# A change to a kernel

A Trainium2 kernel in Tile. Each change is traced through the code before it is run; then its result is given, and at the end why.

## The inputs

From the reference program:

~~~python
D_MODEL = 1024
BATCH = 1
SEQ = 512
DEPTH = 2
CHUNK = 64
EPS = 1e-6
HEAD_DIM = 64
ATTN_WIDTH = D_MODEL // 2
ATTN_HEADS = ATTN_WIDTH // HEAD_DIM
ROPE_DIM = HEAD_DIM // 4
ROPE_THETA = 500000.0
IDX_HEADS = 4
IDX_DIM = 64
IDX_SCALE = (IDX_DIM ** -0.5) * (IDX_HEADS ** -0.5)
TOPK_MAX = 256
QBLOCK = 64
CONV_WIDTH = D_MODEL // 2
CONV_GROUPS = 8
CONV_K = 3
N_BRANCH = 2
MLP_HIDDEN = 4 * D_MODEL
PROJ_SIZES = (ATTN_WIDTH, ATTN_WIDTH, ATTN_WIDTH, IDX_HEADS * IDX_DIM, IDX_DIM, IDX_HEADS,
              CONV_WIDTH, CONV_WIDTH, CONV_WIDTH, N_BRANCH * D_MODEL)
IN_COLS = sum(PROJ_SIZES)
DEPTH_2 = 1
ATTN_WIDTH_2 = D_MODEL // 2
ATTN_HEAD_DIM = 64
N_ATTN_HEADS = ATTN_WIDTH_2 // ATTN_HEAD_DIM
MLSTM_WIDTH = D_MODEL - ATTN_WIDTH_2
N_MLSTM_HEADS = 4
MLSTM_HEAD_DIM = MLSTM_WIDTH // N_MLSTM_HEADS
MLSTM_CHUNK = 64
CONV_WIDTH_2 = 4
DILATED_PATTERNS = ((128, 1), (512, 4), (2048, 16))
ATTN_BLOCK = 128
ATTN_SCALE = ATTN_HEAD_DIM ** -0.5
N_MOD = 6
def setup_inputs(seed=0):
    out = dict(first_inputs(seed))
    for name, value in second_inputs(seed + 1).items():
        if name != "x":
            out[name + "_2"] = value
    return out
def setup_inputs(seed=0):
    import zlib
    import numpy as np
    out = dict(_drawn_inputs(seed))
    spreads = {}
    factors = {'g_mix_2': 5.21,
     'b_conv_2': 64.0,
     'b_igate_2': 64.0,
     'q_norm_g_2': 8.0,
     'k_norm_g_2': 8.0,
     'mlstm_norm_g_2': 22.047,
     'g_ffn_2': 11.193}
    for name, (base, spread) in spreads.items():
        noise = np.random.default_rng([zlib.crc32(name.encode()), seed]).standard_normal(out[name].shape)
        drawn = base * np.exp(spread * noise) if base else spread * noise
        out[name] = __import__('jax').numpy.asarray(drawn.astype(out[name].dtype))
    for name, factor in factors.items():
        out[name] = (out[name] * factor).astype(out[name].dtype)
    return out
~~~

## The kernel

This version passes the check below. Parts that the changes do not touch are left out, as marked.

~~~python
import math
from collections import deque
from contextlib import ExitStack
import concourse.bass as bass
import concourse.tile as tile
from concourse import mybir
from concourse._compat import with_exitstack
F32 = mybir.dt.float32
F32R = mybir.dt.float32r
AF = mybir.ActivationFunctionType
ALU = mybir.AluOpType
PSUM = bass.MemoryType.PSUM
P = 128
T = 512
D = 1024
NT = T // P
KT = D // P
EPS = 1e-6
NEG = -1.0e30
INADM = -3.0e38
TAKEN = -3.3e38
TAKEN_CUT = -3.2e38
FF2 = 2816
C_NMIX, C_NMLP, C_NFIN, C_GMIX, C_GFFN = 0, 16, 32, 40, 48
# ... lines 25 to 27 left out
C_QG, C_KG = 120, 121
C_MG = 122
C_BADA = 126
C_GB = 174
C_C = 175
NCOLS = 183
K_ID, K_ONE, K_M0, K_RC, K_RS = 0, 128, 256, 384, 896
K_RES = 1408
K_DB = 1408
K_TRI, K_TRM, K_S32, K_O32 = 1920, 2048, 2176, 2208
K_SQ, K_SN = 2432, 2944
NCONST = 3456
class Prog:
    def __init__(self, split, ahead):
        self.items = []
        self.split = split
        self.ahead = ahead
    def run(self):
# ... lines 46 to 51 left out
        for kind, pay in self.items:
            if kind == "unit":
                while nxt < len(units) and nxt <= cur + self.ahead:
                    self.split(units[nxt])
                    nxt += 1
                cur += 1
                credit += rate
                while credit >= 1.0:
                    credit -= 1.0
                    if bg:
# ... lines 62 to 68 left out
            elif kind == "drain":
                while bg:
                    bg.popleft()()
def interleave(a, b):
# ... lines 73 to 75 left out
    for i, x in enumerate(a):
        out.extend(x)
        while j < nb and (j + 1) * na <= (i + 1) * nb:
            out.extend(b[j])
            j += 1
    while j < nb:
        out.extend(b[j])
        j += 1
    return out
@with_exitstack
def blocks_kernel(ctx: ExitStack, tc: tile.TileContext, a: dict, out: bass.AP, stop=None):
    nc = tc.nc
    dve, act, pe = nc.vector, nc.scalar, nc.tensor
    cp = ctx.enter_context(tc.tile_pool(name="cp", bufs=1))
    xp = ctx.enter_context(tc.tile_pool(name="xp", bufs=1))
    gp = ctx.enter_context(tc.tile_pool(name="gp", bufs=60))
    bp = ctx.enter_context(tc.tile_pool(name="bp", bufs=1))
    rawp = ctx.enter_context(tc.tile_pool(name="rawp", bufs=3))
    whp = ctx.enter_context(tc.tile_pool(name="whp", bufs=4))
    sp = ctx.enter_context(tc.tile_pool(name="sp", bufs=4))
    mmp = ctx.enter_context(tc.tile_pool(name="mmp", bufs=4, space=PSUM))
    atp = ctx.enter_context(tc.tile_pool(name="atp", bufs=3, space=PSUM))
    otp = ctx.enter_context(tc.tile_pool(name="otp", bufs=1, space=PSUM))
    uid = [0]
    def nm(s):
        uid[0] += 1
        return f"{s}_{uid[0]}"
    def slot(dt=F32, w=T):
        return gp.tile([P, w], dt, tag="g", name=nm("g"))
    def mmbank():
        return mmp.tile([P, T], F32, tag="mm", name=nm("mm"))
    def atbank():
        return atp.tile([P, T], F32, tag="at", name=nm("at"))
    def small(w, tag):
        return sp.tile([P, w], F32, tag=tag, name=nm(tag))
    cols = cp.tile([P, NCOLS], F32, name="cols")
    kon = cp.tile([P, K_RES], F32, name="kon")
    epsc = cp.tile([P, 1], F32, name="epsc")
    modc = cp.tile([P, 48], F32, name="modc")
    dve.memset(epsc, EPS)
    ident = kon[:, K_ID : K_ID + P]
    ones = kon[:, K_ONE : K_ONE + P]
    mask0 = kon[:, K_M0 : K_M0 + P]
    def col(c):
        return cols[:, c : c + 1]
    x = [xp.tile([P, T], F32, name=f"x{j}") for j in range(KT)]
    raws = {}
    def fetch(chunk):
        W, r0, kt, c0, cw = chunk
        raw = rawp.tile([P, kt, cw], F32, tag="raw", name=nm("raw"))
        nc.sync.dma_start(raw, W[r0 : r0 + kt * P, c0 : c0 + cw].rearrange("(k p) c -> p k c", p=P))
        return raw
    def split(u):
        chunk, k0, kn, cc0, ccn = u["src"]
        if id(chunk) not in raws:
            raws[id(chunk)] = fetch(chunk)
        raw = raws[id(chunk)][:, k0 : k0 + kn, cc0 : cc0 + ccn]
        hi = whp.tile([P, kn, ccn], F32R, tag="wh", name=nm("wh"))
        lo = whp.tile([P, kn, ccn], F32R, tag="wl", name=nm("wl"))
        act.copy(hi, raw)
        dve.tensor_sub(lo, raw, hi.bitcast(F32))
        u["hi"], u["lo"] = hi, lo
    prog = Prog(split, 2)
    I = prog.items
    def chunk(W, r0, kt, c0, cw):
        return [W, r0, kt, c0, cw]
    def halves(ch):
        us = []
        for c in range(0, ch[4], 256):
            us.append({"src": (ch, 0, ch[2], c, min(256, ch[4] - c))})
        return us
    def linear(W, row0, kts, c0, widths, xs, evac, parts_=1):
        pieces = []
        bank = {}
        total = sum(kts)
        cw = sum(widths)
        TW = T // parts_
        steps = []
        kbase = 0
        for kt in kts:
            ch = chunk(W, row0 + kbase * P, kt, c0, cw)
            us = halves(ch)
            steps.append((kbase, kt, us))
            kbase += kt
        for part in range(parts_):
            cs = slice(part * TW, (part + 1) * TW)
            for kbase, kt, us in steps:
                for u in us:
                    u0, un = u["src"][3], u["src"][4]
                    first = part == 0
                    off = 0
                    for j, w in enumerate(widths):
                        o = off - u0
                        off += w
                        if not 0 <= o < un:
                            continue
                        def emit(u=u, j=j, o=o, w=w, kb=kbase, kt=kt, cs=cs):
                            if kb == 0:
                                bank[j] = mmbank()
                            ps = bank[j][:w, :TW]
                            for k in range(kt):
                                hi, lo = xs(kb + k)
                                wh = u["hi"][:, k, o : o + w]
                                wl = u["lo"][:, k, o : o + w]
                                st = kb + k == 0
                                en = kb + k == total - 1
                                pe.matmul(ps, wh, hi[:, cs], start=st, stop=False)
                                pe.matmul(ps, wh, lo[:, cs], start=False, stop=False)
                                pe.matmul(ps, wl, hi[:, cs], start=False, stop=en)
                            if kb + kt == total:
                                evac(j, bank.pop(j)[:, :TW], cs)
                        pieces.append(([("unit", u)] if first else []) + [("do", emit)])
                        first = False
        return pieces
    def linear_tok(W, c0, xs, evac):
        pieces = []
        bank = {}
        for s in range(2):
            ch = chunk(W, s * 4 * P, 4, c0, 512)
            for h in range(2):
                u = {"src": (ch, 2 * h, 2, 0, 512)}
                for i in range(NT):
                    def emit(u=u, i=i, kb=4 * s + 2 * h):
                        if kb == 0:
                            bank[i] = mmbank()
                        ps = bank[i]
                        for k in range(2):
                            hi, lo = xs(kb + k)
                            xh = hi[:, i * P : (i + 1) * P]
                            xl = lo[:, i * P : (i + 1) * P]
                            wh = u["hi"][:, k, :]
                            wl = u["lo"][:, k, :]
                            pe.matmul(ps, xh, wh, start=kb + k == 0, stop=False)
                            pe.matmul(ps, xl, wh, start=False, stop=False)
                            pe.matmul(ps, xh, wl, start=False, stop=kb + k == KT - 1)
                        if kb + 2 == KT:
                            evac(i, bank.pop(i), slice(0, T))
                    pieces.append(([("unit", u)] if i == 0 else []) + [("do", emit)])
        return pieces
    def add(pieces):
        for p in pieces:
            I.extend(p)
    def do(f):
        I.append(("do", f))
    def flat(pieces):
        return [it for p in pieces for it in p]
    S = {}
    def hilo(src):
        hi = slot(F32R)
        lo = slot(F32R)
        act.copy(hi, src)
        dve.tensor_sub(lo, src, hi.bitcast(F32))
        return hi, lo
    def prep(key, j, gcol):
        hi = slot(F32R)
        lo = slot(F32R)
        act.activation(hi, x[j], AF.Copy, scale=gcol)
        dve.scalar_tensor_tensor(lo, x[j], gcol, hi.bitcast(F32), op0=ALU.mult, op1=ALU.subtract)
        S[key, j] = (hi, lo)
        square(key, j)
    def square(key, j, scale=1.0, cs=slice(0, T)):
        if j == 0:
            if (key, "ss") not in S:
                S[key, "ss"] = slot()
            act.activation(S[key, "ss"][:, cs], x[j][:, cs], AF.Square, scale=scale)
        else:
            sq = slot()
            act.activation(sq[:, cs], x[j][:, cs], AF.Square, scale=scale)
            dve.tensor_add(S[key, "ss"][:, cs], S[key, "ss"][:, cs], sq[:, cs])
    def rstd(key):
        ps = atbank()
        pe.matmul(ps, ones, S[key, "ss"], start=True, stop=True)
        sd = slot()
        act.activation(sd, ps, AF.Sqrt, bias=epsc, scale=1.0 / D)
        rs = slot()
        dve.reciprocal(rs, sd)
        S[key, "rs"] = rs
    SWAP = [(i + 8) % 16 if i < 16 else i for i in range(32)]
    def rope(ps, rows, outs):
        sh = slot()
        t = slot()
        dve.stream_shuffle(sh[:rows], ps[:rows], SWAP)
        dve.tensor_mul(t[:rows], ps[:rows], S["Cr"][:rows])
        dve.tensor_mul(sh[:rows], sh[:rows], S["Sr"][:rows])
        for o in outs:
            dve.tensor_add(o, t[:rows], sh[:rows])
    def attn_unit(pair, i, stacks, V, bias, O):
        st = {}
        W = (i + 1) * P
        def scores():
            qs, ql, ks = stacks[pair]
            WM = max(W, 2 * P)
            for hh in range(2):
                r = slice(64 * hh, 64 * hh + 64)
                ps = atbank()
                pe.matmul(ps[:, :WM], qs[hh][:, i * P : (i + 1) * P], ks[hh][:, :WM], start=True, stop=False)
                pe.matmul(ps[:, :WM], ql[r, i * P : (i + 1) * P], ks[hh][r, :WM], start=False, stop=True)
                s = slot()
                nmax = small(1, "nm")
                dve.tensor_tensor_reduce(
                    s[:, :W], ps[:, :W], bias(i), scale=-0.125, scalar=3.0e38,
                    op0=ALU.add, op1=ALU.min, accum_out=nmax,
                )
                den = small(1, "den")
                S["exp"] = act.activation(s[:, :W], s[:, :W], AF.Exp, bias=nmax, scale=-1.0, accum_out=den)
                rec = small(1, "rec")
                dve.reciprocal(rec, den)
                act.activation(s[:, :W], s[:, :W], AF.Copy, scale=rec)
                st[hh] = s
        def transp():
            for hh in range(2):
                ps = atbank()
                s = st.pop(hh)
                for j in range(i + 1):
                    pe.transpose(ps[:, j * P : (j + 1) * P], s[:, j * P : (j + 1) * P], ident)
                pt = slot()
                if hh == 0:
                    dve.tensor_copy(pt[:, :W], ps[:, :W])
                else:
                    act.copy(pt[:, :W], ps[:, :W])
                st["T", hh] = pt
        def product():
            if i == 0:
                S["ops"] = otp.tile([P, T], F32, tag="ot", name=nm("ot"))
            ops = S["ops"]
            for j in range(i + 1):
                for hh in range(2):
                    h = 2 * pair + hh
                    pe.matmul(
                        ops[64 * hh : 64 * hh + 64, i * P : (i + 1) * P],
                        V(j)[:, 64 * h : 64 * h + 64],
                        st["T", hh][:, j * P : (j + 1) * P],
                        start=j == 0,
                        stop=j == i,
                    )
            st.pop(("T", 0))
            st.pop(("T", 1))
            if i == NT - 1:
                O[pair] = hilo(ops)
                stacks.pop(pair)
        return scores, transp, product
    def parts(q32, k32):
        qs = [slot(F32R), slot(F32R)]
        ks = [slot(F32R), slot(F32R)]
        ql = slot(F32R)
        for hh in range(2):
            r = slice(64 * hh, 64 * hh + 64)
            o = slice(64 - 64 * hh, 128 - 64 * hh)
            act.copy(ks[hh][r], k32[r])
            act.copy(qs[hh][r], q32[r])
            dve.tensor_sub(ks[hh][o], k32[r], ks[hh][r].bitcast(F32))
            act.copy(qs[hh][o], q32[r])
            dve.tensor_sub(ql[r], q32[r], qs[hh][r].bitcast(F32))
        return qs, ql, ks
    def attn_pieces(q, k, V, bias, O):
        stacks = {}
        def stack(pair):
            def f():
                stacks[pair] = parts(q.pop(pair), k.pop(pair))
            return ("do", f)
        us = [attn_unit(a_, i, stacks, V, bias, O) for a_ in range(4) for i in range(NT)]
        n = len(us)
        pieces = []
        I.append(stack(0))
        for t in range(n + 2):
            p = []
            if t < n and t % NT == 1 and t // NT < 3:
                p.append(stack(t // NT + 1))
            if t < n:
                p.append(("do", us[t][0]))
            if 1 <= t <= n:
                p.append(("do", us[t - 1][1]))
            if t >= 2:
                p.append(("do", us[t - 2][2]))
            for it in p:
                pieces.append([it])
        return pieces
    def dma_in():
        nc.sync.dma_start(cols, a["cols"])
        for j in range(4):
            nc.sync.dma_start(x[j], a["xT"][j * P : (j + 1) * P, :])
        raws[id(first_chunk[0])] = fetch(first_chunk[0])
        for j in range(4, KT):
            nc.sync.dma_start(x[j], a["xT"][j * P : (j + 1) * P, :])
        nc.sync.dma_start(kon, a["const"][:, :K_RES])
        for j in range(KT):
            prep("n", j, col(C_NMIX + j))
    first_chunk = []
    def sqrt_table():
        with tc.issue_after(S["act"].ins):
            act.activation(small(1, "nm"), epsc, AF.Sqrt)
    def layer1(l, nextprep):
        W = a["w_in"][l]
        key = ("mix", l)
        def xs(k):
            return S["n", k]
        iq = {}
        iwc = {}
        def evA(j, ps, cs):
            if j < 2:
                t = slot()
                rope(ps, P, [t])
                ql = slot(F32R)
                for hh in range(2):
                    qs = slot(F32R)
                    r = slice(64 * hh, 64 * hh + 64)
                    o = slice(64 - 64 * hh, 128 - 64 * hh)
                    act.copy(qs[r], t[r])
                    act.copy(qs[o], t[r])
                    dve.tensor_sub(ql[r], t[r], qs[r].bitcast(F32))
                    iq[2 * j + hh] = (qs, ql)
            else:
                t = slot()
                rope(ps, 64, [t[0:64, :]])
                for hh in range(2):
                    ks = slot(F32R)
                    r = slice(64 * hh, 64 * hh + 64)
                    o = slice(64 - 64 * hh, 128 - 64 * hh)
                    act.copy(ks[r], t[0:64])
                    iq["k", hh] = ks
                    dve.tensor_sub(ks[o], t[0:64], iq["k", 0][0:64].bitcast(F32))
                iw = slot()
                dve.tensor_mul(iw[0:4, :], ps[64:68, :], S["n", "rs"][64:68, :])
                iq["w"] = iw
        def norm():
            rstd("n")
            rs = S["n", "rs"]
            Cr, Sr, rs2 = slot(), slot(), slot()
            dve.tensor_mul(Cr, kon[:, K_RC : K_RC + T], rs)
            dve.tensor_mul(Sr, kon[:, K_RS : K_RS + T], rs)
            S["Cr"], S["Sr"] = Cr, Sr
        def norm2():
            rs = S["n", "rs"]
            rs2 = slot()
            dve.tensor_mul(rs2, rs, rs)
            S["rs2"] = rs2
            rcol = small(NT, "rcol")
            for i in range(NT):
                junk = small(P, "junk")
                dve.scalar_tensor_tensor(
                    junk, rs[:, i * P : (i + 1) * P], 1.0, ident,
                    op0=ALU.mult, op1=ALU.mult, accum_out=rcol[:, i : i + 1],
                )
            S["rcol"] = rcol
        gA = linear(W, 0, [4, 4], 1536, [P, P, 68], xs, evA)
        if l == 0:
            first_chunk.append(gA[0][0][1]["src"][0])
            do(dma_in)
        add(gA[:3])
        do(norm)
        add(gA[3:])
        do(norm2)
        q, k, V = {}, {}, {}
        def evq(j, ps, cs):
            q[j] = slot()
            rope(ps, P, [q[j]])
        def evk(j, ps, cs):
            k[j] = slot()
            rope(ps, P, [k[j]])
        acc = {}
        biasr = {}
        def iwcols():
            ps = atbank()
            for i in range(NT):
                pe.transpose(ps[:, 4 * i : 4 * i + 4], iq["w"][0:4, i * P : (i + 1) * P], ident[0:4, 0:4])
            c = small(4 * NT, "iwc")
            act.activation(c, ps[:, : 4 * NT], AF.Copy, scale=1.0 / 16.0)
            iwc[0] = c
            iq.pop("w")
        def iscore(i, h):
            def f():
                W_ = (i + 1) * P
                r = slice(64 * (h % 2), 64 * (h % 2) + 64)
                ps = atbank()
                qs, ql = iq[h]
                ks = iq["k", h % 2]
                pe.matmul(ps[:, :W_], qs[:, i * P : (i + 1) * P], ks[:, :W_], start=True, stop=False)
                pe.matmul(ps[:, :W_], ql[r, i * P : (i + 1) * P], ks[r, :W_], start=False, stop=True)
                wc = iwc[0][:, 4 * i + h : 4 * i + h + 1]
                if h == 0:
                    acc[i] = slot()
                    dve.tensor_scalar(acc[i][:, :W_], ps[:, :W_], 0.0, wc, op0=ALU.max, op1=ALU.mult)
                else:
                    t = slot()
                    act.activation(t[:, :W_], ps[:, :W_], AF.Relu)
                    dve.scalar_tensor_tensor(acc[i][:, :W_], t[:, :W_], wc, acc[i][:, :W_], op0=ALU.mult, op1=ALU.add)
                if h == 3:
                    dve.memset(acc[i][0:64, W_ - 64 : W_], INADM)
                if h == 3 and i == NT - 1:
                    iq.clear()
            return f
        def topk(i, r):
            def f():
                W_ = (i + 1) * P
                m8 = small(8, "m8")
                dve.max(m8, acc[i][:, :W_])
                dve.match_replace(acc[i][:, :W_], m8, acc[i][:, :W_], TAKEN)
                if r == 15:
                    if i == 1:
                        biasr[0] = bp.tile([P, 1152], F32, tag="bias", name=nm("bias"))
                    o = {1: 0, 2: 256, 3: 640}[i]
                    dve.tensor_scalar(biasr[0][:, o : o + W_], acc.pop(i)[:, :W_], TAKEN_CUT, NEG, op0=ALU.is_gt, op1=ALU.mult)
                    biasr[i] = biasr[0][:, o : o + W_]
            return f
        gq = linear(W, 0, [4, 4], 0, [P] * 4, xs, evq)
        gk = linear(W, 0, [4, 4], 512, [P] * 4, xs, evk)
        add(gq[:2])
        do(iwcols)
        I.append(("rate", 2.0))
        I.append(("bg", [iscore(i, h) for i in (1, 2, 3) for h in range(4)]))
        I.append(("bg", [topk(i, r) for i in (1, 2, 3) for r in range(16)]))
        add(gq[2:])
        add(gk)
        def evv(i, ps, cs):
            V[i] = slot()
            act.activation(V[i], ps, AF.Copy, scale=S["rcol"][:, i : i + 1])
        add(linear_tok(W, 1024, xs, evv))
        cc, cv, ycv = {}, {}, {}
        def evC(j, ps, cs):
            cc[j] = slot()
            act.copy(cc[j], ps)
        def evH(j, ps, cs):
            t = cc.pop(j)
            dve.tensor_mul(t, ps, t)
            dve.tensor_mul(t, t, S["rs2"])
            y = slot()
            w = [col(C_CW1 + 12 * l + 4 * n + j) for n in range(3)]
            act.activation(y, t, AF.Copy, scale=w[2])
            dve.scalar_tensor_tensor(y[:, 1:], t[:, : T - 1], w[1], y[:, 1:], op0=ALU.mult, op1=ALU.add)
            dve.scalar_tensor_tensor(y[:, 2:], t[:, : T - 2], w[0], y[:, 2:], op0=ALU.mult, op1=ALU.add)
            cv[j] = y
        def evB(j, ps, cs):
            t = cv.pop(j)
            dve.tensor_mul(t, ps, t)
            dve.tensor_mul(t, t, S["n", "rs"])
            ycv[j] = hilo(t)
        add(linear(W, 0, [4, 4], 2372, [P] * 4, xs, evC))
        add(linear(W, 0, [4, 4], 2884, [P] * 4, xs, evH))
        add(linear(W, 0, [4, 4], 1860, [P] * 4, xs, evB))
        g1, g0 = {}, {}
        def evg1(g):
            def f(j, ps, cs):
                t = slot()
                dve.tensor_mul(t, ps, S["n", "rs"])
                act.activation(t, t, AF.Sigmoid)
                g1[4 * g + j] = t
            return f
        def evyc(g):
            def f(j, ps, cs):
                t = g1[4 * g + j]
                dve.tensor_mul(t, ps, t)
            return f
        def evg0(g):
            def f(j, ps, cs):
                t = slot()
                dve.tensor_mul(t, ps, S["n", "rs"])
                g0[4 * g + j] = t
            return f
        for g in range(2):
            add(linear(W, 0, [4, 4], 4420 + 512 * g, [P] * 4, xs, evg1(g)))
        for g in range(2):
            add(linear(a["w_conv_out"][l], 0, [4], 512 * g, [P] * 4, lambda k: ycv[k], evyc(g)))
        I.append(("drain", None))
        do(ycv.clear)
        O = {}
        def bias(i):
            return mask0 if i == 0 else biasr[i]
        g0p = []
        for g in range(2):
            g0p += linear(W, 0, [4, 4], 3396 + 512 * g, [P] * 4, xs, evg0(g))
        at = attn_pieces(q, k, lambda j: V[j], bias, O)
        I.extend(interleave(at, g0p))
        def sig0():
            with tc.issue_after(S["exp"].ins):
                for j in range(KT):
                    act.activation(g0[j], g0[j], AF.Sigmoid)
            for d in (q, k, V, biasr):
                d.clear()
            for j in range(KT):
                S.pop(("n", j))
        do(sig0)
        m = {}
        def evao(g):
            def f(j, ps, cs):
                j = 4 * g + j
                t = g0.pop(j)
                dve.tensor_mul(t, ps, t)
                dve.tensor_add(t, t, g1.pop(j))
                m[j] = hilo(t)
            return f
        for g in range(2):
            add(linear(a["w_attn_out"][l], 0, [4], 512 * g, [P] * 4, lambda k: O[k], evao(g)))
        do(O.clear)
        def evmix(g):
            def f(j, ps, cs):
                j = 4 * g + j
                dve.tensor_add(x[j], ps, x[j])
                prep("n", j, col(C_NMLP + 8 * l + j))
            return f
        for g in range(2):
            add(linear(a["w_mix_out"][l], 0, [4, 4], 512 * g, [P] * 4, lambda k: m[k], evmix(g)))
        do(m.clear)
        hid = {}
        def evup(c, g):
            def f(j, ps, cs):
                r = slot()
                dve.scalar_tensor_tensor(r, ps, 0.0, S["n", "rs"], op0=ALU.max, op1=ALU.mult)
                S["act"] = act.activation(r, r, AF.Square)
                hid[c, 4 * g + j] = hilo(r)
            return f
        def evdn(c, g):
            def f(j, ps, cs):
                j = 4 * g + j
                dve.tensor_add(x[j][:, cs], ps, x[j][:, cs])
                if c == 3:
                    nextprep(j, cs)
            return f
        def up(c):
            p = []
            for g in range(2):
                p += linear(a["w_mlp_up"][l], 0, [4, 4], 1024 * c + 512 * g, [P] * 4, xs, evup(c, g))
            return p
        def down(c):
            p = []
            for g in range(2):
                p += linear(a["w_mlp_down"][l], 1024 * c, [4, 4], 512 * g, [P] * 4, lambda k: hid[c, k], evdn(c, g),
                            parts_=2 if l == 1 and c == 3 and g == 1 else 1)
            def free():
                for k in range(KT):
                    hid.pop((c, k))
            p.append([("do", free)])
            return p
        def freen():
            for j in range(KT):
                S.pop(("n", j))
        u0 = up(0)
        add(u0[:2])
        do(lambda: rstd("n"))
        if l == 1:
            do(ada_start)
            I.append(("rate", 0.8))
            I.append(("bg", [ada(n) for n in range(48)] + [ada_end]))
        add(u0[2:])
        add(up(1))
        add(down(0))
        add(up(2))
        add(down(1))
        add(up(3))
        do(freen)
        add(down(2))
        I.append(("drain", None))
        if l == 1:
            do(sqrt_table)
        add(down(3))
    modp = cp.tile([P, 2, 48], F32, name="modp")
    def ada_start():
        for n in range(2):
            cb = slot()
            nc.gpsimd.dma_start(cb, a["cb"][:, T * n : T * (n + 1)])
            act.activation(cb, cb, AF.Silu)
            S["cb", n] = cb
    def ada(n):
        def f():
            for n2 in range(2):
                w = slot()
                nc.gpsimd.dma_start(w, a["w_ada"][n * P : (n + 1) * P, T * n2 : T * (n2 + 1)])
                dve.scalar_tensor_tensor(
                    w, w, 1.0, S["cb", n2], op0=ALU.mult, op1=ALU.mult, accum_out=modp[:, n2, n : n + 1]
                )
        return f
    gm = cp.tile([P, KT], F32, name="gm")
    gf = cp.tile([P, KT], F32, name="gf")
    def ada_end():
        S.pop(("cb", 0))
        S.pop(("cb", 1))
        dve.tensor_add(modc, modp[:, 0, :], modp[:, 1, :])
        dve.tensor_add(modc, modc, cols[:, C_BADA : C_BADA + 48])
        dve.scalar_tensor_tensor(gm, modc[:, 8:16], 1.0, cols[:, C_GMIX : C_GMIX + 8], op0=ALU.add, op1=ALU.mult)
        dve.tensor_mul(gm, gm, cols[:, C_NFIN : C_NFIN + 8])
        dve.scalar_tensor_tensor(gf, modc[:, 32:40], 1.0, cols[:, C_GFFN : C_GFFN + 8], op0=ALU.add, op1=ALU.mult)
    SH_M, GT_M, SH_F, GT_F = 0, 16, 24, 40
    def colsum(keys, cs):
        ps = atbank()
        i0, n = cs.start // P, (cs.stop - cs.start) // P
        for m, key in enumerate(keys):
            for i in range(n):
                c = n * m + i
                pe.matmul(ps[:, c : c + 1], S[key, "ss"][:, (i0 + i) * P : (i0 + i + 1) * P], ones[:, 0:1], start=True, stop=True)
            if cs.stop == T:
                S.pop((key, "ss"))
        return ps, n
    def spread(c, n):
        d = slot()
        for i in range(n):
            dve.tensor_scalar(d[:, i * P : (i + 1) * P], ident, c[:, i : i + 1], None, op0=ALU.mult)
        ps = atbank()
        pe.matmul(ps[:, : n * P], ones, d[:, : n * P], start=True, stop=True)
        return ps[:, : n * P]
    def hnorm(key, bank, g, sh, cs, js=range(KT)):
        js = list(js)
        ts = {}
        def scaled(j):
            t = ts[j] = slot()
            dve.scalar_tensor_tensor(t[:, cs], x[j][:, cs], g[:, j : j + 1], bank, op0=ALU.mult, op1=ALU.mult)
# ... lines 680 to 691 left out
    def norm_parts(bank, g, sh, cs):
        if cs.start == 0:
            hnorm("h", bank, g, sh, cs, range(4))
            S["rest"] = lambda: hnorm("h", bank, g, sh, cs, range(4, KT))
        else:
            S.pop("rest")()
            hnorm("h", bank, g, sh, cs)
    def fin_sq(j, cs):
        square("f1", j, cs=cs)
        square("f2", j, scale=col(C_NFIN + j), cs=cs)
        if j == KT - 1 and cs.start == 0:
            fin(slice(0, T // 2))
    def fin(cs):
        ps, n = colsum(["f1", "f2"], cs)
        v, r12 = small(NT, "n4"), small(NT, "n4")
        r1 = small(NT, "n4")
        dve.tensor_scalar(v[:, :n], ps[:, 0:n], EPS / D, EPS * EPS, op0=ALU.mult, op1=ALU.add)
        dve.scalar_tensor_tensor(v[:, :n], ps[:, n : 2 * n], 1.0 / D, v[:, :n], op0=ALU.mult, op1=ALU.add)
        act.activation(r12[:, :n], v[:, :n], AF.Sqrt)
        dve.reciprocal(r12[:, :n], r12[:, :n])
        act.activation(r1[:, :n], ps[:, 0:n], AF.Sqrt, bias=epsc, scale=1.0 / D)
        norm_parts(spread(r12, n), gm, SH_M, cs)
        S["r1", cs.start] = r1
    def fin_x(cs):
        n = (cs.stop - cs.start) // P
        r1 = S.pop(("r1", cs.start))
        dve.reciprocal(r1[:, :n], r1[:, :n])
        b1 = spread(r1, n)
        for j in range(KT):
            dve.scalar_tensor_tensor(x[j][:, cs], x[j][:, cs], col(C_NFIN + j), b1, op0=ALU.mult, op1=ALU.mult)
    def ffn_norm(cs):
        ps, n = colsum(["n2"], cs)
        r = small(NT, "n4")
        act.activation(r[:, :n], ps[:, 0:n], AF.Sqrt, bias=epsc, scale=1.0 / D)
        dve.reciprocal(r[:, :n], r[:, :n])
        norm_parts(spread(r, n), gf, SH_F, cs)
    def block2():
        W = a["w_in_2"]
        def xs(k):
            return S["h", k]
        C2 = {}
        def consts2():
            for n, (o, w) in {"db": (K_DB, T), "misc": (K_TRI, 2 * P + 64), "sq": (K_SQ, T), "sn": (K_SN, T)}.items():
                C2[n] = slot()
                nc.gpsimd.dma_start(C2[n][:, :w], a["const"][:, o : o + w])
            for n in ("sq", "sn"):
                r = slot(F32R)
                act.copy(r, C2[n])
                C2[n] = r
            C2["tri"] = C2["misc"][:, 0:P]
            C2["trm"] = C2["misc"][:, P : 2 * P]
            C2["s32"] = C2["misc"][:, 2 * P : 2 * P + 32]
            C2["o32"] = C2["misc"][:, 2 * P + 32 : 2 * P + 64]
        q, k, V, sq = {}, {}, {}, {}
        def evqk(d):
            def f(j, ps, cs):
                if cs.start == 0:
                    d[j], sq[j] = slot(), slot()
                act.copy(d[j][:, cs], ps)
                act.activation(sq[j][:, cs], ps, AF.Square)
            return f
        def select(ps, sel, t):
            pe.matmul(ps, sel, t[0], start=True, stop=False)
            pe.matmul(ps, sel, t[1], start=False, stop=True)
        def qk1(nm_):
            def f():
                ps = atbank()
                for j in range(4):
                    pe.matmul(ps[32 * j : 32 * j + 32, :], C2["s32"], sq.pop(j), start=True, stop=True, tile_position=(0, 32 * j))
                t = slot()
                act.activation(t, ps, AF.Sqrt, bias=epsc, scale=1.0 / 64)
                dve.reciprocal(t, t)
                S[nm_] = hilo(t)
            return f
        def qk2(nm_, d, gc):
            def f():
                t = S.pop(nm_)
                for j in range(4):
                    ps = atbank()
                    select(ps, C2["sq"][:, P * j : P * (j + 1)], t)
                    dve.scalar_tensor_tensor(d[j], d[j], col(gc), ps, op0=ALU.mult, op1=ALU.mult)
            return f
        do(consts2)
        ga = linear(W, 0, [4, 4], 0, [P] * 4, xs, evqk(q), parts_=2)
        do(lambda: fin(slice(T // 2, T)))
        add(ga)
        do(lambda: fin_x(slice(0, T // 2)))
        do(lambda: fin_x(slice(T // 2, T)))
        gk = linear(W, 0, [4, 4], 512, [P] * 4, xs, evqk(k))
        add(gk[:2])
        do(qk1("rq"))
# ... lines 783 to 785 left out
        def evv(d):
            def f(i, ps, cs):
                d[i] = slot()
                act.copy(d[i], ps)
            return f
        gv = linear_tok(W, 1024, xs, evv(V))
        add(gv[:2])
        do(qk1("rk"))
# ... lines 794 to 796 left out
        G = {}
        def evG(j, ps, cs):
            t = slot()
            act.activation(t[:8, :], ps[:8, :], AF.Identity, bias=cols[:8, C_GB : C_GB + 1])
            G["r"] = t
        add(linear(W, 0, [4, 4], 3584, [8], xs, evG))
        def gates1():
            ps = atbank()
# ... lines 805 to 807 left out
            gt = bp.tile([P, NT, 8], F32, tag="gt", name="gt")
            dve.tensor_copy(gt, ps[:, : 8 * NT].rearrange("p (i g) -> p i g", g=8))
            z = gt[:, :, 4:8]
            u = bp.tile([P, NT, 4], F32, tag="gu", name="gu")
            v = bp.tile([P, NT, 4], F32, tag="gv", name="gv")
            w = bp.tile([P, NT, 4], F32, tag="gw", name="gw")
            lf = bp.tile([P, NT, 4], F32, tag="lf", name="lf")
# ... lines 815 to 827 left out
        def gates2():
# ... lines 829 to 832 left out
            bt = bp.tile([P, 2, NT, 4], F32, tag="bt", name="bt")
            dve.tensor_copy(bt.rearrange("p n i h -> p (n i h)"), ps[:, 0:32])
            ab = bp.tile([P, NT, NT, 4], F32, tag="ab", name="ab")
# ... lines 836 to 848 left out
        def gates3():
# ... lines 850 to 859 left out
            N = slot()
# ... lines 861 to 871 left out
        def evconv(d, base):
            def f(j, ps, cs):
                c = slot()
                act.copy(c, ps)
                y = slot()
                w = [col(C_CW2 + 8 * n + base + j) for n in range(4)]
                act.activation(y, c, AF.Identity, scale=w[3], bias=col(C_CB2 + base + j))
                for n in range(3):
                    s = 3 - n
                    dve.scalar_tensor_tensor(y[:, s:], c[:, : T - s], w[n], y[:, s:], op0=ALU.mult, op1=ALU.add)
                d[j] = y
            return f
        def evog(j, ps, cs):
            og[j] = slot()
            act.copy(og[j], ps)
        O = {}
        db = lambda i: C2["db"][:, (3 - i) * P : T]
        pieces = linear(W, 0, [4, 4], 1536, [P] * 4, xs, evconv(qm, 0))
        pieces[2] = pieces[2] + [("do", gates1)]
        pieces[6] = pieces[6] + [("do", gates2)]
        pk = linear(W, 0, [4, 4], 2048, [P] * 4, xs, evconv(km, 4))
        pk[4] = pk[4] + [("do", gates3)]
        pieces += pk
        pieces += linear_tok(W, 2560, xs, evv(vm))
        I.extend(interleave(attn_pieces(q, k, lambda j: V[j], db, O), pieces))
        def post_attn():
            for d in (q, k, V):
                d.clear()
            with tc.issue_after(S["exp"].ins):
                for j in range(4):
                    for d in (qm, km):
                        act.activation(d[j], d[j], AF.Silu)
            C2.pop("db")
            C2.pop("sq")
        do(post_attn)
        M = {}
        PT = {}
        num = {}
        def place(h, j):
            if j == 0:
                PT[h, 0] = slot()
            elif j == 1:
                t = slot()
                PT[h, 1] = t[:, 0:384]
                PT[h, 3] = t[:, 384:512]
            elif j == 2:
                if h % 2 == 0:
                    M["half"] = slot()
                PT[h, 2] = M["half"][:, 256 * (h % 2) : 256 * (h % 2) + 256]
        def decay(h):
            def f():
                nb = atbank()
                select(nb, C2["sn"][:, P * h : P * (h + 1)], G["N"])
                for j in range(NT):
                    place(h, j)
                dg = slot()
                for j in range(NT):
                    dve.tensor_add(dg[:, j * P : (j + 1) * P], nb[:, j * P : (j + 1) * P], C2["trm"])
                for j in range(NT):
                    for i in range(j, NT):
                        src = dg if i == j else nb
                        act.activation(
                            PT[h, j][:, (i - j) * P : (i - j + 1) * P], src[:, i * P : (i + 1) * P],
                            AF.Exp, scale=-1.0, bias=G["ab"][:, j, i, h : h + 1],
                        )
            return f
        def sprod(h, j):
            def f():
                ps = atbank()
                w = T - j * P
                pe.matmul(ps[:, :w], km[h][:, j * P : (j + 1) * P], qm[h][:, j * P :], start=True, stop=True)
                dve.scalar_tensor_tensor(PT[h, j], ps[:, :w], 128.0 ** -0.5, PT[h, j], op0=ALU.mult, op1=ALU.mult)
            return f
        def nprod(h):
            def f():
                ps = atbank()
                for j in range(NT):
                    pe.matmul(ps[:, j * P :], vm[j][:, P * h : P * (h + 1)], PT[h, j], start=j == 0, stop=j == NT - 1)
                num[h] = slot()
                act.copy(num[h], ps)
                num["s", h] = slot()
                act.activation(num["s", h], ps, AF.Square)
            return f
# ... lines 955 to 969 left out
        def mtail2():
            ss = atbank()
            for h in range(4):
                pe.matmul(ss[32 * h : 32 * h + 32, :], C2["o32"], num.pop(("s", h)), start=True, stop=True, tile_position=(0, 32 * h))
            t = G.pop("den")
            dve.scalar_tensor_tensor(t, ss, 1.0 / 128.0, t, op0=ALU.mult, op1=ALU.add)
            act.activation(t, t, AF.Sqrt)
            dve.reciprocal(t, t)
            G["f"] = hilo(t)
            with tc.issue_after(S["exp"].ins):
                for h in range(4):
                    act.activation(og[h], og[h], AF.Sigmoid)
        hm = {}
        def mtail3():
            for h in range(4):
                ps = atbank()
                select(ps, C2["sn"][:, P * h : P * (h + 1)], G["f"])
                t = num.pop(h)
                dve.scalar_tensor_tensor(t, t, col(C_MG + h), ps, op0=ALU.mult, op1=ALU.mult)
                dve.tensor_mul(t, t, og.pop(h))
                hm[h] = hilo(t)
            G.clear()
            C2.clear()
        core = []
        for h in range(4):
            core.append([("do", decay(h))])
        for h in range(4):
            for j in range(NT):
                core.append([("do", sprod(h, j))])
        for h in range(4):
            core.append([("do", nprod(h))])
        core.append([("do", mtail1)])
        I.extend(interleave(core, linear(W, 0, [4, 4], 3072, [P] * 4, xs, evog)))
        def after_proj():
            for j in range(KT):
                S.pop(("h", j))
            for d in (qm, km, vm):
                d.clear()
        do(after_proj)
        do(mtail2)
        def evout(g):
            def f(j, ps, cs):
                j = 4 * g + j
                dve.scalar_tensor_tensor(x[j][:, cs], ps, modc[:, GT_M + j : GT_M + j + 1], x[j][:, cs], op0=ALU.mult, op1=ALU.add)
                square("n2", j, cs=cs)
                if j == KT - 1 and cs.start == 0 and cs.stop < T:
                    ffn_norm(cs)
            return f
        def mx(k_):
            return O[k_] if k_ < 4 else hm[k_ - 4]
        for g in range(2):
            p = linear(a["w_out_2"], 0, [4, 4], 512 * g, [P] * 4, mx, evout(g), parts_=1 + g)
            if g == 0:
                p[2] = p[2] + [("do", mtail3)]
# ... lines 1024 to 1028 left out
        def gateup(c, g):
            c0 = (8 * c + 2 * g) * P
            chg = chunk(a["w_gate_2"], 0, 8, c0, 256)
            chu = chunk(a["w_up_2"], 0, 8, c0, 256)
            us = {(w, s): {"src": (ch, 4 * s, 4, 0, 256)} for s in range(2) for w, ch in (("g", chg), ("u", chu))}
            nparts = 2 if c == 0 and g == 0 else 1
            TW = T // nparts
            bank = {}
            pieces = []
            for part in range(nparts):
                cs = slice(part * TW, (part + 1) * TW)
                for s in range(2):
                    for wch in ("g", "u"):
                        u = us[wch, s]
                        for j in range(2):
                            def emit(u=u, s=s, wch=wch, j=j, cs=cs):
# ... lines 1045 to 1057 left out
                                if wch == "g":
                                    t = bank["s", j] = slot()
                                    act.activation(t[:, cs], ps, AF.Silu)
                                else:
                                    t = bank.pop(("s", j))
                                    dve.tensor_mul(t[:, cs], ps, t[:, cs])
# ... lines 1064 to 1067 left out
                                    dve.tensor_sub(lo[:, cs], t[:, cs], hi[:, cs].bitcast(F32))
                            pieces.append(([("unit", u)] if j == 0 and part == 0 else []) + [("do", emit)])
            return pieces
        def up(c):
            p = []
            for g in range(4 if c < 2 else 3):
                p += gateup(c, g)
            return p
        def evff(c, g):
            def f(j, ps, cs):
                j = 4 * g + j
                dve.scalar_tensor_tensor(x[j], ps, modc[:, GT_F + j : GT_F + j + 1], x[j], op0=ALU.mult, op1=ALU.add)
                if c == 2:
                    nc.sync.dma_start(out[j * P : (j + 1) * P, :], x[j])
            return f
        def down(c):
            p = []
            kts = [4, 4] if c < 2 else [4, 2]
            for g in range(2):
                p += linear(a["w_down_2"], 1024 * c, kts, 512 * g, [P] * 4, lambda k_: ff[c, k_], evff(c, g))
            def free():
                for k_ in range(sum(kts)):
                    ff.pop((c, k_))
            p.append([("do", free)])
            return p
        add(up(0))
# ... lines 1094 to 1098 left out
    def debug_out():
        for j in range(KT):
            nc.sync.dma_start(out[j * P : (j + 1) * P, :], x[j])
    def prep_next(l):
        return lambda j, cs: prep("n", j, col(C_NMIX + 8 * l + j))
    if stop == "l0":
        layer1(0, lambda j, cs: None)
# ... lines 1106 to 1108 left out
    layer1(0, prep_next(1))
    layer1(1, fin_sq if stop is None else (lambda j, cs: None))
    if stop == "l1":
        do(debug_out)
# ... lines 1113 to 1116 left out
_OUT = (D, T)
def _pack(inputs):
    import numpy as np
    f = {k: np.asarray(v) for k, v in inputs.items()}
    def cl(v):
        return np.ascontiguousarray(v.reshape(-1, P).T)
    parts = [cl(f["norm_mix"]), cl(f["norm_mlp"]), cl(f["norm_final"]), cl(f["g_mix_2"]), cl(f["g_ffn_2"]),
             cl(f["conv_w"]), cl(f["w_conv_2"]), cl(f["b_conv_2"]),
             cl(np.tile(f["q_norm_g_2"].reshape(-1), 2)), cl(np.tile(f["k_norm_g_2"].reshape(-1), 2)),
# ... lines 1126 to 1129 left out
    parts += [gb, cl(f["c_2"])]
    cols = np.concatenate(parts, axis=1)
    assert cols.shape[1] == NCOLS, cols.shape
    K = np.zeros((P, NCONST), np.float32)
    p = np.arange(P)
# ... lines 1135 to 1140 left out
    C = np.ones((P, T), np.float32)
# ... lines 1142 to 1162 left out
    A = {
        "xT": np.ascontiguousarray(f["x"][0].T),
        "cols": cols,
        "const": K,
        "cb": np.ascontiguousarray(np.broadcast_to(f["c_2"].reshape(1, D), (P, D))),
        "w_ada": np.ascontiguousarray(f["w_ada_2"][0].T),
# ... lines 1169 to 1174 left out
def kernel(**inputs):
# ... lines 1176 to 1182 left out
    args = {n: nc.dram_tensor(n, v.shape, _mybir.dt.from_np(v.dtype), kind="ExternalInput").ap() for n, v in arrays.items()}
    o = nc.dram_tensor("out_0_dram", _OUT, _mybir.dt.float32, kind="ExternalOutput").ap()
# ... lines 1185 to 1189 left out
~~~

## The check

Each version is built for the chip and then run in the instruction-level simulator with its race detector on. The run must end, and the outputs must be finite and agree with the reference within bounds. A version can fail by a data race, a semaphore race, a deadlock, NaN or inf, wrong values, a read of memory that it has not written, or a refusal by the build. The simulator fills memory that was never written with NaN and refuses most reads of bytes that still belong to an earlier tile. Tile gives a tile its slot at its first write; tiles of one tag take their slots in the order in which the code first writes them, while other ready work may be reordered; a deadlock over slots is found when the kernel is built.

## Change 1, to the kernel above

~~~diff
--- before.py
+++ after.py
@@ -350,17 +350,20 @@
             for it in p:
                 pieces.append([it])
         return pieces
-    def dma_in():
-        nc.sync.dma_start(cols, a["cols"])
-        for j in range(4):
-            nc.sync.dma_start(x[j], a["xT"][j * P : (j + 1) * P, :])
-        raws[id(first_chunk[0])] = fetch(first_chunk[0])
-        for j in range(4, KT):
-            nc.sync.dma_start(x[j], a["xT"][j * P : (j + 1) * P, :])
-        nc.sync.dma_start(kon, a["const"][:, :K_RES])
-        for j in range(KT):
-            prep("n", j, col(C_NMIX + j))
-    first_chunk = []
+    START = [1, 1, 2, 4]
+    def dma_in(chunks):
+        def f():
+            nc.sync.dma_start(cols, a["cols"])
+            j = 0
+            for ch in chunks:
+                for _ in range(ch[2]):
+                    nc.scalar.dma_start(x[j], a["xT"][j * P : (j + 1) * P, :])
+                    j += 1
+                raws[id(ch)] = fetch(ch)
+            nc.scalar.dma_start(kon, a["const"][:, :K_RES])
+            for j in range(KT):
+                prep("n", j, col(C_NMIX + j))
+        return f
     def sqrt_table():
         with tc.issue_after(S["act"].ins):
             act.activation(small(1, "nm"), epsc, AF.Sqrt)
@@ -417,13 +420,12 @@
                     op0=ALU.mult, op1=ALU.mult, accum_out=rcol[:, i : i + 1],
                 )
             S["rcol"] = rcol
-        gA = linear(W, 0, [4, 4], 1536, [P, P, 68], xs, evA)
+        gA = linear(W, 0, [4, 4] if l else START, 1536, [P, P, 68], xs, evA)
         if l == 0:
-            first_chunk.append(gA[0][0][1]["src"][0])
-            do(dma_in)
-        add(gA[:3])
+            do(dma_in([gA[3 * n][0][1]["src"][0] for n in range(3)]))
+        add(gA[:-3])
         do(norm)
-        add(gA[3:])
+        add(gA[-3:])
         do(norm2)
         q, k, V = {}, {}, {}
         def evq(j, ps, cs):
~~~

### Trace

1. The diff, hunk by hunk.
   - Hunk 1 adds `START = [1, 1, 2, 4]` and turns `dma_in` into a factory taking `chunks`. The loads of `x[j]` and `kon` move from `nc.sync` to `nc.scalar`. The two fixed loops over `range(4)` and `range(4, KT)` become one loop nest counted by `ch[2]`. `first_chunk` goes away. Buffers touched: `cols`, `x[0..7]`, `kon`, tag `raw` (3 slots) and the `raws` dictionary.
   - Hunk 2 gives `gA` the split `[4, 4] if l else START`, passes three chunks to `dma_in`, and moves `norm` before the last three pieces (`gA[:-3]`, `gA[-3:]`). Tags touched: `raw`, `wh`, `wl`, `mm`, `at`, `g`.

2. Shape of `gA`. The widths are [128, 128, 68], so `cw` is 324. `halves` steps by 256 and gives two units, (0, 256) and (256, 68).
   - With u0 = 0 and un = 256, the offsets o = 0 and 128 pass `0 <= o < un` and o = 256 does not, which makes two pieces.
   - With u0 = 256, only j = 2 passes (o = 0), which makes one piece.
   - That is three pieces per step: 6 for layer 1 and 12 for layer 0.

3. Is `gA[3 * n][0][1]["src"][0]` a chunk for n = 0, 1, 2? Pieces 0, 3 and 6 each open with `("unit", u)`, since `first = part == 0` holds at the first piece of each unit. `u["src"]` is `(ch, 0, ch[2], c, ...)`, so index 0 is the chunk list `[W, r0, kt, c0, cw]`, and `ch[2]` is `kt`. The three chunks have kt = 1, 1 and 2, with r0 = 0, 128 and 256. Indexing is sound.

4. Do the accumulation flags survive kt = 1? For kb = 0, `bank[j] = mmbank()` and `st = kb + k == 0` starts the group. The kbase values are 0, 1, 2, 4. The final step has kb + kt = 4 + 4 = 8 = `total`, and `en` is true at kb + k = 7. Three of the four `mm` banks are open. The group has one start and one stop per bank, so the sum over k = 0..7 is complete in form.

5. Is `norm` still ahead of `evA`? `evA` runs only when kb + kt == total, in pieces 9, 10 and 11, which are `gA[-3:]`. `norm` writes `S["Cr"]`, `S["Sr"]` and `S["n", "rs"]` before them. For l = 1 the six pieces split as 3 and 3, exactly as before. This ordering holds.

6. Raw slots. `dma_in` fetches three chunks, filling the 3 slots of tag `raw`. The fourth chunk (kt = 4) is fetched by `split` when its first unit, number 6, is reached, since `id(chunk) not in raws`. Its slot is the first chunk's, whose readers are the `act.copy` and `dve.tensor_sub` of units 0 and 1, both written earlier. No cycle comes from that. The largest raw tile stays [P, 4, 512] or bigger elsewhere, so the tag does not grow.

7. Weight slots. Tags `wh` and `wl` have 4 slots. `while nxt < len(units) and nxt <= cur + self.ahead` with ahead = 2 splits units at most two beyond the current one, so in `gA`, in code order, three are in use at once, within 4. The opening lines of `run` are left out; the printed loop is unchanged.

8. Engine legality of the moved loads. The Trainium skill, on DMA bandwidth and descriptors, lists plain transfers issued from SP or ACT as hardware-generated, and `x[j]` and `kon` are same-dtype copies. Two issuing engines now feed transfers whose completions are unordered, but the destinations differ and each consumer reads a tracked tile. `cols` on the sync queue precedes `prep`'s `gcol` read through a dependency on `cols` itself. No race is visible here.

9. Which `x[j]` are loaded? Run the nest by hand, starting at j = 0:
   - chunk 0, `ch[2]` = 1: loads x[0], then j = 1, then `fetch`.
   - chunk 1, `ch[2]` = 1: loads x[1], then j = 2, then `fetch`.
   - chunk 2, `ch[2]` = 2: loads x[2] and x[3], then j = 4, then `fetch`.
   - There is no chunk 3 in the list, because the caller uses `for n in range(3)`.

   The loop ends with j = 4. The next line is the `kon` load. The total loaded is 1 + 1 + 2 = 4 tiles, whereas KT = D // P = 8.

10. Is there another writer of x[4..7] before the first read? The removed line `for j in range(4, KT): nc.sync.dma_start(x[j], ...)` was the one that loaded them. `split` fetches only `W` data into `raw`, never `x`. `x = [xp.tile(...)]` allocates without writing, and no memset of `x` is printed. The next writer of `x[j]` is `evmix`, `dve.tensor_add(x[j], ps, x[j])`, which itself reads x[j] and comes far later.

11. The first reader. `for j in range(KT): prep("n", j, ...)` follows at once. At j = 3, `act.activation(hi, x[3], AF.Copy, scale=gcol)` reads loaded bytes. At j = 4 the same line reads x[4], whose bytes no instruction has written; Tile has not even given the tile a slot by a write. `dve.scalar_tensor_tensor(lo, x[j], ...)` and `square` read it too. The same holds for j = 5, 6 and 7.

12. Could this turn up differently? If the read were let through, the NaN fill would enter `S["n", "ss"]` through `square` and then `rstd`, making every output NaN. That comes after the read itself. No alternative order helps, since no load exists to be reordered ahead. The omitted body parts of `run` only order items and cannot add a load.

13. Weighing. Slots, banks, flags, `norm` placement and the scalar-queue DMAs all close in steps 2 to 8. The one fault is certain on every schedule: x[4] to x[7] are read by `prep` with nothing having loaded them. The forecast is a read of never-written memory at `prep("n", 4, ...)`, with NaN or a builder complaint over the unwritten tile as the less likely faces of the same fault.

Verdict before the run: it reads memory that it has not written, or goes out of bounds (chance of passing: 2 in 100).

### Result

The version read memory that it had not written, or went out of bounds.

~~~text
RuntimeError: Attempt to read data for sbuf tensor x4_94 (id: 14) accessed memory that's uninitialized
~~~

## Trying a fix

Steps 9 to 11 found it: the tensor `x4_94` in the message is `x[4]`, the first tile the chunk nest misses. The repair must load `x[4]` to `x[7]` before `prep`. A tail loop does so without a fourth early `fetch` on the three `raw` slots.

~~~diff
--- before.py
+++ after.py
@@ -361,4 +361,6 @@
                     j += 1
                 raws[id(ch)] = fetch(ch)
+            for j in range(j, KT):
+                nc.scalar.dma_start(x[j], a["xT"][j * P : (j + 1) * P, :])
             nc.scalar.dma_start(kon, a["const"][:, :K_RES])
             for j in range(KT):
~~~

After the nest `j` is 4, so `range(j, KT)` loads exactly tiles 4 to 7, and every `prep` then reads written bytes. The `x` tiles have their own slots, so the loads add no slot wait, and the `raw` tag keeps three early fetches. What remains is a fault hidden behind the early stop, in the finer chunks of `START` or the later `norm`; the printed counts show none. Chance of passing: 94 in 100.

The patched version passed the check.

The run confirms that the four missing tiles were the fault and that no second fault was hidden behind it in this check; the patched version was not run on a chip. The patch cures the fault: it supplies the missing loads and adds no slot wait; `prep` waits for each new load, as it must. The finer split, the early fetches, the later `norm` and the scalar queue all stay, so nothing of the change is given up.

## Why change 1 failed

The rule is the checker's, stated in the text on the check: a version can fail by a read of memory that it has not written. Before the change, two fixed loops in `dma_in`, over `range(4)` and `range(4, KT)`, covered the whole range that `prep` reads, whatever the chunks were. On a chip (not run) the code settles the harm: rows 512 to 1023 of `xT` would never be loaded, and half of the input would be leftover SBUF bytes.

The trace in hindsight. The forecast was right, and by the real cause. Step 9 decided it by the count, and steps 10 and 11 excluded another writer and named the reader. The result settles the doubt in step 13: the build raised no complaint, and the unwritten read came first. Step 12's NaN in every output was not reached, so it remains not run. Step 7 rested partly on the left-out opening of `run`; nothing in the verdict depended on it. The trace named no second fault, and the patched version's pass shows none under this check.

To carry over. When fixed-range loads are regrouped under a list of chunks, add up the trips over the list the caller actually passes and compare the total with the range of the loop that reads the tiles.
